# A change to a kernel

A Trainium2 kernel in raw Bass. Each change is traced through the code before it is run; then its result is given, and at the end why.

## The inputs

From the reference program:

~~~python
D_MODEL = 1024
BATCH = 1
SEQ = 256
DEPTH = 1
GRID_W = 64
N_Q_HEADS = 16
N_KV_HEADS = 4
HEAD_DIM = 64
ROPE_THETA = 10000.0
Q_BLOCK = 128
SSD_EXPAND = 2
D_INNER = SSD_EXPAND * D_MODEL
SSD_HEAD_DIM = 64
N_SSD_HEADS = D_INNER // SSD_HEAD_DIM
N_SSD_GROUPS = 4
D_STATE = 128
D_CONV = 5
CHUNK = 128
D_FF = 4 * D_MODEL
EPS = 1e-6
ATTN_Q_DIM = N_Q_HEADS * HEAD_DIM
ATTN_KV_DIM = N_KV_HEADS * HEAD_DIM
CONV_DIM = D_INNER + 2 * N_SSD_GROUPS * D_STATE
D_IN_PROJ = ATTN_Q_DIM + 2 * ATTN_KV_DIM + CONV_DIM + D_INNER + 2 * N_SSD_HEADS + 2 * D_MODEL
CHUNK_2 = 64
QBLK = 128
MIX_WIDTH = D_MODEL
DIFF_QK_DIM = 64
DIFF_V_DIM = 2 * DIFF_QK_DIM
DIFF_HEADS = (MIX_WIDTH // 2) // DIFF_V_DIM
SB_DIM = 64
SB_HEADS = (MIX_WIDTH // 2) // SB_DIM
NUM_BUCKETS = 32
MAX_DISTANCE = 128
D_FF_2 = ((8 * D_MODEL + 3 * 256 - 1) // (3 * 256)) * 256
DIFF_Q_COLS = DIFF_HEADS * 2 * DIFF_QK_DIM
DIFF_V_COLS = DIFF_HEADS * DIFF_V_DIM
SB_COLS = SB_HEADS * SB_DIM
def setup_inputs(seed=0):
    out = dict(first_inputs(seed))
    for name, value in second_inputs(seed + 1).items():
        if name != "x":
            out[name + "_2"] = value
    return out
def setup_inputs(seed=0):
    import zlib
    import numpy as np
    out = dict(_drawn_inputs(seed))
    spreads = {}
    factors = {'norm1_w': 8.0,
     'norm2_w': 5.201,
     'q_norm_w': 8.0,
     'k_norm_w': 8.0,
     'conv_b': 22.338,
     'ssd_D': 200.0,
     'ssd_norm_w': 25.11,
     'q_norm_w_2': 3.34,
     'k_norm_w_2': 3.428,
     'lambda_q1_2': 8.0,
     'lambda_k1_2': 6.873,
     'lambda_q2_2': 200.0,
     'diff_out_norm_w_2': 24.036,
     'lambda_k2_2': 64.0,
     'sb_out_norm_w_2': 26.501,
     'norm2_w_2': 8.0}
    for name, (base, spread) in spreads.items():
        noise = np.random.default_rng([zlib.crc32(name.encode()), seed]).standard_normal(out[name].shape)
        drawn = base * np.exp(spread * noise) if base else spread * noise
        out[name] = __import__('jax').numpy.asarray(drawn.astype(out[name].dtype))
    for name, factor in factors.items():
        out[name] = (out[name] * factor).astype(out[name].dtype)
    return out
~~~

## The kernel

This version passes the check below. Parts that the changes do not touch are left out, as marked.

~~~python
import concourse.bass as bass
from concourse import mybir
from contextlib import ExitStack
import numpy as np
T = 256
P = 128
NT = T // P
D = 1024
KD = D // P
NQ, NKV, HD = 16, 4, 64
DI = 2048
ND = DI // P
NH, NG = 32, 4
HG = NH // NG
# ... lines 15 to 20 left out
EPS = 1e-6
# ... lines 22 to 56 left out
TABS = (("ident", P), ("le", P), ("ge", P), ("gt", P), ("lt", P), ("ones", P), ("swap", P),
# ... lines 58 to 68 left out
def transformer_pair(nc, w_dram, x_dram, cols_dram, tabs_dram, tabs2_dram, out_dram):
# ... lines 70 to 75 left out
    def place(name, shape, dt, at=None):
        size = -(-4 * int(np.prod(shape[1:])) // 32) * 32
        if at is None:
            at = here[0]
            here[0] += size
        return nc.alloc_sbuf_tensor_at(name, shape, dt, offset=at)
# ... lines 82 to 85 left out
    mod = place("mod", [P, 48], f32)
    mscale = place("mscale", [P, 2 * KD], f32)
    root = place("root", [P, NT], f32)
    rcol = place("rcol", [P, NT], f32)
# ... lines 90 to 96 stand in the diff
    cols = place("cols", [P, NCOL], f32)
    tabs0 = here[0]
# ... lines 99 to 102 left out
    dec = place("dec", [P, NT, NH], f32)
    rq0 = here[0]
# ... lines 105 to 110 stand in the diff
    eb = place("eb", [P, 2 * 512], f32, A0 - 4 * KB)
    ind = place("ind", [P, 2 * NH], f32r, rq0)
# ... lines 113 to 126 left out
    btok = place("btok", [P, NT, NG * P], f32, A0 + 78 * KB)
# ... lines 128 to 131 left out
    sqx = place("sqx", [P, KD, T], f32, A0 + 54 * KB)
# ... lines 133 to 163 left out
    sqn = place("sqn", [P, KD, T], f32, A0 + 82 * KB)
# ... lines 165 to 188 left out
    def tab(name, rows=P):
        return tabs[0:rows, TSPAN[name][0]:TSPAN[name][1]]
# ... lines 191 to 197 left out
    with ctx:
        banks = [ctx.enter_context(nc.psum_tensor(f"bank{i}", [P, 512], f32)) for i in range(8)]
        gemm_bank, side = banks[:2], banks[2:]
# ... lines 201 to 208 left out
        def sem(name):
            return ctx.enter_context(nc.semaphore(name))
# ... lines 211 to 218 left out
        sq_done = sem("sq_done")
        ss_done = sem("ss_done")
        root_done = sem("root_done")
# ... lines 222 to 227 stand in the diff
        csil_done, modp_done, mod_done = sem("csil_done"), sem("modp_done"), sem("mod_done")
        dtf_done, dtt_done = sem("dtf_done"), sem("dtt_done")
# ... lines 230 to 281 left out
        USE = {"dt": 0}
# ... lines 283 to 334 left out
        def _(pool):
            steps = [0]
            def rope(n):
# ... lines 338 to 340 left out
                nc.gpsimd.tensor_tensor(out=rot2[:, n % 2, :], in0=rope_block(n), in1=tab("cos"),
                                        op=ALU.mult).then_inc(qcos_done, 1)
            def rotated(n):
                pool.wait_ge(qsin_done, n + 1)
                pool.wait_ge(qcos_done, n + 1)
                nc.gpsimd.tensor_tensor(out=rope_block(n), in0=rot1[:, n % 2, :], in1=rot2[:, n % 2, :],
                                        op=ALU.add).then_inc(qrot_done, 1)
# ... lines 348 to 358 left out
            def decayed(i):
# ... lines 360 to 364 left out
                nc.gpsimd.tensor_tensor(out=xd[:, :].rearrange("p (h d) -> p h d", d=HD), in0=x,
                                        in1=spread(w, 2, HD), op=ALU.mult).then_inc(xd_done, 1)
            def squares(i):
                g, t = i % NG, i // NG
                pool.wait_ge(ysq_done, i + 1)
                dst = sqs[:, t * P:(t + 1) * P]
                for j in range(4):
                    src = yt[:, i % 2, j * P:(j + 1) * P]
                    if g == 0 and j == 0:
                        ins = nc.gpsimd.tensor_copy(dst, src)
                    else:
# ... lines 376 to 379 left out
                        ins = nc.gpsimd.tensor_tensor(out=dst, in0=dst, in1=src, op=ALU.add)
                    if j < 3:
                        ins.then_inc(pool_step, 1)
                        steps[0] += 1
                    else:
                        ins.then_inc(sqs_done, 1)
# ... lines 386 to 405 left out
            for i in range(8):
                group_halves(i)
                if i == NG:
                    pool.wait_ge(segf_done, NG)
                    own_rows(1, 0)
                    pool.wait_ge(segb_done, NG)
# ... lines 412 to 421 left out
        def _(act):
            steps = [0]
            def step(ins):
                ins.then_inc(act_step, 1)
# ... lines 426 to 440 left out
            def both(u):
                return gemm_bank[u % 2][:, :]
# ... lines 443 to 452 stand in the diff
                buf = h32 if n == 0 else hn
                for b in range(KD):
                    act.wait_ge(hx_done, KD * n + b + 1)
                    if n == 0:
                        ins = nc.scalar.activation(hhi[:, b, :], buf[:, b, :], ACT.Identity,
                                                   bias=mod[:, b:b + 1], scale=mscale[:, b:b + 1])
                    elif n == 1:
                        ins = nc.scalar.activation(hhi[:, b, :], buf[:, b, :], ACT.Identity,
                                                   bias=mod[:, 24 * n + b:24 * n + b + 1])
                    else:
                        ins = nc.scalar.activation(hhi[:, b, :], buf[:, b, :], ACT.Copy)
                    ins.then_inc(h_done, 1)
            act.dma_start(cols[:, 0:KD], cols_dram[:, 0:KD]).then_inc(c_in, 16)
            act.dma_start(xres[:, :, :], x_dram).then_inc(x_in, 16)
# ... lines 467 to 470 left out
            nc.scalar.activation(csil[:, :], col("c", 0, KD), ACT.Silu).then_inc(csil_done, 1)
# ... lines 472 to 478 stand in the diff
            act.dma_start(tabs[:, P:NTAB], tabs_dram[:, P:NTAB]).then_inc(tabs_in, 16)
# ... lines 480 to 486 left out
            for i in range(6):
# ... lines 488 to 490 left out
                dst = (qt[:, 2 * i:2 * i + 2, :] if i < 4 else kvt[:, 2 * (i - 4):2 * (i - 4) + 2, :])
                nc.scalar.activation(dst.rearrange("p a t -> p (a t)"), both(USE["q"] + i), ACT.Copy)\
                  .then_inc(qkv_out, 1)
                if i < 5:
                    act.wait_ge(qkv_out, i + 1)
                    at = 2 + 2 * i if i < 4 else 0
                    nc.scalar.activation(sqq[:, at:at + 2, :], dst, ACT.Square).then_inc(qsq_done, 1)
                if i == 1:
# ... lines 499 to 501 left out
                    step(nc.scalar.activation(dte[:, :, :], dte[:, :, :], ACT.Exp, scale=-1.0))
# ... lines 503 to 563 left out
            def token_major(n):
                dst = btok[:, :, n * T:(n + 1) * T] if n < 2 else xtok[:, :, (n - 2) * T:(n - 1) * T]
# ... lines 566 to 569 left out
            for i in range(9):
# ... lines 571 to 581 left out
                if i < 8:
                    dst, u, s = zt[:, 2 * i:2 * i + 2, :], USE["z"] + i, z_out
                else:
                    dst, u, s = tat[:, 0:2, :], USE["ga"], ga_out
                nc.scalar.activation(dst.rearrange("p a t -> p (a t)"), both(u), ACT.Copy).then_inc(s, 1)
# ... lines 587 to 592 left out
            def iteration_exps(i):
# ... lines 594 to 602 left out
                nc.scalar.activation(yt[:, i % 2, :], side[4][:, :], ACT.Exp, scale=-1.0).then_inc(ebc_done, 1)
            def iteration_decays(i):
                act.wait_ge(late_done, 2 * i + 2)
                nc.scalar.activation(eb[:, :], eb[:, :], ACT.Exp, scale=-1.0).then_inc(eb_done, 1)
# ... lines 607 to 611 left out
            def iteration_parts(i):
                g, t = i % NG, i // NG
                act.wait_ge(yw_done, i + 1)
                nc.scalar.activation(yt[:, i % 2, :], yt[:, i % 2, :], ACT.Square).then_inc(ysq_done, 1)
# ... lines 616 to 618 left out
            def iteration_weights(i):
# ... lines 620 to 623 left out
                for h in range(HG):
                    nc.scalar.activation(kw_[:, h, :], cbf[:, :], ACT.Copy,
                                         scale=dtk[:, t, g * HG + h:g * HG + h + 1]).then_inc(kf_done, 1)
# ... lines 627 to 661 left out
            nc.scalar.activation(root[:, :], side[4][:, 0:NT], ACT.Sqrt, bias=epsc[:, 0:1],
                                 scale=1.0 / DI).then_inc(sroot_done, 1)
# ... lines 664 to 667 left out
                nc.scalar.activation(mghi[:, i, :], mg32[:, i % 2, :], ACT.Copy).then_inc(mgh_done, 1)
            for i in range(4):
# ... lines 670 to 676 stand in the diff
            def relu_chunk(i, turn=None):
                c = FIRST["m1"] + i
# ... lines 679 to 684 left out
                nc.scalar.activation(at_block(fhi, 2 * i, 2, turn, 2 * TURN), fr[:, i % 2, :], ACT.Square)\
# ... lines 686 to 690 left out
                    relu_chunk(i, turn)
            for i in range(16):
# ... lines 693 to 699 stand in the diff
                part, into = zm[:, 4 * k:4 * k + 4, :], sp2[:, 4 * k:4 * k + 4, :]
                step(nc.scalar.activation(into, part, ACT.Abs))
                after()
                step(nc.scalar.activation(into, into, ACT.Exp, scale=-1.0))
# ... lines 704 to 729 left out
            def out_squares(n):
# ... lines 731 to 734 left out
                nc.scalar.activation(ysq2[:, n % 2, :], bank[:, :], ACT.Square).then_inc(y2sq_done, 1)
# ... lines 736 to 740 left out
            def mixed_first(n):
                act.wait_ge(y2t_done, n + 1)
                if n < 2:
                    bank, dst, w = side[n], mdhi[:, 2 * n:2 * n + 2, :], sm2[:, 80:81]
                else:
                    bank, dst, w = side[2 + n], hhi[:, 2 * n:2 * n + 2, :], col("sow")
                nc.scalar.activation(dst.rearrange("p a t -> p (a t)"), bank[:, :], ACT.Identity,
                                     scale=w).then_inc(mxh_done, 1)
            for i in range(12):
# ... lines 750 to 802 left out
                dst = p2[:, 2 * i:2 * i + 2, :]
                nc.scalar.activation(dst.rearrange("p a t -> p (a t)"), both(USE["in2"] + i), ACT.Copy)\
                  .then_inc(in2_out, 1)
                if i < 4:
                    act.wait_ge(in2_out, i + 1)
                    nc.scalar.activation(sq2[:, 2 * i:2 * i + 2, :], dst, ACT.Square).then_inc(qsq_done, 1)
# ... lines 809 to 824 left out
            mixed_first(3)
            for i in range(2, 4):
# ... lines 827 to 833 stand in the diff
                split(c + AHEAD, turn)
                out_of(c, turn)
# ... lines 836 to 850 left out
        def _(dve):
            steps = [0]
            def step(ins):
                ins.then_inc(dve_step, 1)
# ... lines 855 to 866 left out
            def modulation(i):
# ... lines 868 to 876 left out
                for k in range(4):
# ... lines 878 to 881 left out
                    if kb == 0:
                        ins = nc.vector.tensor_scalar(a, w, csil[:, kb:kb + 1], None, ALU.mult)
                    else:
                        ins = nc.vector.scalar_tensor_tensor(out=a, in0=w, scalar=csil[:, kb:kb + 1],
                                                             in1=a, op0=ALU.mult, op1=ALU.add)
                    if k < 3:
                        step(ins)
                    else:
                        ins.then_inc(raw_used[r % RING], 1)
            def modulation_out(first, n, sums):
                dve.wait_ge(modp_done, sums)
                part = slice(first, first + n)
                nc.vector.tensor_tensor(out=mod[:, part], in0=side[5][:, part], in1=col("bada", first, n),
                                        op=ALU.add).then_inc(mod_done, 1)
            def scales(n):
                at = 8 + 24 * n
                dve.wait_ge(mod_done, 1 + 3 * n)
                nc.vector.scalar_tensor_tensor(out=mscale[:, KD * n:KD * n + KD],
# ... lines 900 to 913 stand in the diff
                            w = mscale[:, KD * n + b:KD * n + b + 1]
                        else:
                            w = col("n1w2" if n == 2 else "n2w2", b)
# ... lines 917 to 923 stand in the diff
                        dve.wait_ge(h_done, KD * n + a + 1)
                        if n < 2:
                            ins = nc.vector.scalar_tensor_tensor(
                                out=hlo[:, a, :], in0=buf[:, a, :], scalar=mod[:, 24 * n + a:24 * n + a + 1],
                                in1=hhi[:, a, :].bitcast(f32), op0=ALU.add, op1=ALU.subtract)
                        else:
                            ins = nc.vector.tensor_tensor(out=hlo[:, a, :], in0=buf[:, a, :],
                                                          in1=hhi[:, a, :].bitcast(f32), op=ALU.subtract)
                        ins.then_inc(hlo_done, 1)
            step(nc.vector.memset(epsc[:, :], EPS))
            step(nc.vector.memset(onec[:, :], 1.0))
            dve.wait_ge(csil_done, 1)
# ... lines 936 to 942 stand in the diff
            dve.wait_ge(cols_in, 16)
            step(nc.vector.tensor_scalar(qw8[:, 0:1], col("qw"), HD ** -0.5, None, ALU.mult))
# ... lines 945 to 949 left out
            for b in range(KD + 1):
                if b < KD:
                    dve.wait_ge(hx_done, b + 1)
                    scaled.append(step(nc.vector.tensor_scalar(
                        h0[:, b, :], h32[:, b, :], mscale[:, b:b + 1], mod[:, b:b + 1], ALU.mult, ALU.add)))
# ... lines 955 to 961 left out
            for i in range(6):
                split(FIRST["q"] + i + AHEAD)
                if i == 1:
                    modulation(ADA_FIRST)
                    dve.wait_ge(dtt_done, 1)
                    nc.vector.tensor_tensor(out=dtt[:, :, :], in0=side[4][:, 0:4 * NH].rearrange(
                        "p (t h) -> p t h", t=NT), in1=spread(col("dtb", 0, 2 * NH), 1, NT), op=ALU.add)\
                      .then_inc(dtb_done, 1)
                if i == 3:
                    dve.wait_ge(dtl_done, 1)
                    step(nc.vector.scalar_tensor_tensor(out=dtk[:, :, :], in0=dtt[:, :, :], scalar=0.0,
                                                        in1=dte[:, :, :], op0=ALU.max, op1=ALU.add))
                    after()
                    nc.vector.scalar_tensor_tensor(out=dta[:, :, :], in0=dtk[:, :, :], scalar=-1.0,
                                                   in1=spread(aneg[:, :], 1, NT), op0=ALU.mult, op1=ALU.mult)\
                      .then_inc(dta_done, 1)
            def head_norm(n, block_, w, bank):
                nc.vector.scalar_tensor_tensor(out=block_, in0=block_, scalar=w, in1=bank[:, 0:T],
                                               op0=ALU.mult, op1=ALU.mult).then_inc(qn_done, 1)
# ... lines 981 to 983 left out
            def rotation(n):
# ... lines 985 to 987 left out
                nc.vector.tensor_tensor(out=rot1[:, n % 2, :], in0=side[3 + n % 2][:, 0:T],
                                        in1=tab("sin"), op=ALU.mult).then_inc(qsin_done, 1)
            for i in range(12):
# ... lines 991 to 999 left out
                for k, tap in enumerate((0, 1, 3, 4)):
                    s = tap - CONV // 2
                    lo, hi = max(0, -s), min(T, T - s)
                    for m in range(2):
# ... lines 1004 to 1009 left out
                        ins = nc.vector.scalar_tensor_tensor(
                            out=o, in0=u[:, m * T + lo + s:m * T + hi + s],
                            scalar=col("convw", CONV * f + tap), in1=o, op0=ALU.mult, op1=ALU.add)
                        if k == 3 and m == 1:
                            ins.then_inc(conv_done, 1)
                        else:
                            last[m] = step(ins)
                if i == 0:
                    dve.wait_ge(qroot_done, 1)
                    nc.vector.reciprocal(rq[:, :, :], rqs[:, :, :]).then_inc(rq_done, 1)
# ... lines 1020 to 1028 left out
                    nc.vector.tensor_tensor(out=dec[:, 1, :], in0=dec[:, 1, :], in1=dtk[:, 1, NH:2 * NH],
                                            op=ALU.mult).then_inc(dec_done, 1)
                if i == 2:
                    dve.wait_ge(ident_in, 16)
                    dve.wait_ge(rqx_done, 1)
                    nc.vector.tensor_tensor(out=ind[:, :], in0=tab("ident")[:, 0:2 * NH],
                                            in1=tab("ident")[:, 2 * NH:4 * NH], op=ALU.add).then_inc(sel_done, 1)
                    dve.wait_ge(sel_done, 1)
                    nc.vector.tensor_reduce(dsel[:, :].rearrange("p (d h) -> p d h", d=2),
                                            ind[:, :].bitcast(f32).rearrange("p (d g h) -> p d h g", d=2, g=NG),
                                            AX.X, ALU.add).then_inc(sel_done, 1)
                    nc.vector.tensor_reduce(gsel[:, :], ind[:, :].bitcast(f32).rearrange(
                        "p (d g h) -> p g d h", d=2, g=NG), AX.XY, ALU.add, negate=True).then_inc(sel_done, 1)
                    dve.wait_ge(sel_done, 3)
                    nc.vector.tensor_copy(ngsel[:, :], gsel[:, :]).then_inc(sel_done, 1)
                    nc.vector.tensor_scalar(grp[:, :, :], tabs[:, 0:6 * HD].rearrange("p (a b) -> p a b", a=2), 0.0,
                                            None, ALU.mult).then_inc(sel_done, 1)
# ... lines 1046 to 1051 left out
            def normalised(h):
# ... lines 1053 to 1055 left out
                for t in range(NT):
                    nc.vector.tensor_scalar(prob[:, h % 4, t, :], prob[:, h % 4, t, :],
                                            srec[:, h % 4, t:t + 1], None, ALU.mult).then_inc(norm_done, 1)
# ... lines 1059 to 1082 left out
            def products_masked(i):
# ... lines 1084 to 1086 left out
                for dst, mask in ((cbf, "le"), (cbb, "ge")):
                    nc.vector.tensor_tensor(out=dst[:, :], in0=side[2][:, 0:P], in1=tab(mask),
                                            op=ALU.mult).then_inc(cbm_done, 1)
# ... lines 1090 to 1099 left out
            def decayed_products(i):
# ... lines 1101 to 1111 left out
                nc.vector.tensor_tensor(out=kw2, in0=kw2, in1=eb[:, :], op=ALU.mult).then_inc(w_done, 1)
            def outputs(i):
# ... lines 1114 to 1118 left out
                nc.vector.tensor_tensor(out=y, in0=side[3][:, :], in1=y, op=ALU.mult).then_inc(yor_done, 1)
                dve.wait_ge(yor_done, i + 1)
                dve.wait_ge(yd_done, i + 1)
                nc.vector.tensor_tensor(out=y, in0=side[5][:, :], in1=y, op=ALU.add).then_inc(ydr_done, 1)
# ... lines 1123 to 1129 left out
                nc.vector.tensor_tensor(out=y4, in0=y4, in1=zt[:, 4 * g:4 * g + 4, t * P:(t + 1) * P],
                                        op=ALU.mult).then_inc(yz_done, 1)
                dve.wait_ge(yz_done, i + 1)
                for j in range(4):
                    ins = nc.vector.tensor_scalar(yw[:, j * P:(j + 1) * P], y4[:, j, :],
# ... lines 1135 to 1137 left out
                    else:
                        ins.then_inc(yw_done, 1)
# ... lines 1140 to 1146 left out
            for k in range(12):
# ... lines 1148 to 1166 left out
                if 4 <= k < 8:
# ... lines 1168 to 1171 left out
                    nc.vector.tensor_tensor(out=part, in0=gemm_bank[(USE["ao"] + i) % 2][:, :], in1=part,
                                            op=ALU.mult).then_inc(ta_done, 1)
# ... lines 1174 to 1177 left out
            nc.vector.reciprocal(rcol[:, :], root[:, :]).then_inc(srcol_done, 1)
            dve.wait_ge(gs_out, 4)
            dve.wait_ge(srb_done, 1)
            nc.vector.tensor_tensor(out=gsd[:, :, :], in0=gsd[:, :, :], in1=spread(side[4][:, 0:T], 1, KD),
                                    op=ALU.mult).then_inc(gsr_done, 1)
            dve.wait_ge(gsr_done, 1)
            dve.wait_ge(ta_done, 4)
            for i in range(8):
# ... lines 1186 to 1188 left out
                nc.vector.tensor_tensor(out=so32[:, i % 2, :], in0=gemm_bank[(USE["so"] + i) % 2][:, 0:T],
                                        in1=gsd[:, i, :], op=ALU.mult).then_inc(so_out, 1)
                dve.wait_ge(so_out, i + 1)
                nc.vector.tensor_tensor(out=mg32[:, i % 2, :], in0=so32[:, i % 2, :], in1=tat[:, i, :],
                                        op=ALU.add).then_inc(mg_done, 1)
# ... lines 1194 to 1201 left out
            def add_block(u, half, b, gate):
                p = gemm_bank[u % 2][:, half * T:(half + 1) * T]
                if gate is None:
                    ins = nc.vector.tensor_tensor(out=xres[:, b, :], in0=p, in1=xres[:, b, :], op=ALU.add)
                else:
                    ins = nc.vector.scalar_tensor_tensor(out=xres[:, b, :], in0=p, scalar=gate,
                                                         in1=xres[:, b, :], op0=ALU.mult, op1=ALU.add)
                ins.then_inc(x_new, 1)
# ... lines 1210 to 1215 stand in the diff
                    add_block(USE["wo"] + i, m, b, mod[:, 16 + b:17 + b])
                if i == 0:
# ... lines 1218 to 1221 left out
            inverse_root(1)
            dve.wait_ge(sq_done, 2 * KD)
            dve.wait_ge(mgl_done, 8)
            normed(1)
            def squared_chunk(i, turn=None):
                split(FIRST["m1"] + i + AHEAD, turn)
                dve.wait_ge(fr_done, turned(i + 1, turn))
                nc.vector.tensor_tensor(out=ff[:, i % 2, :], in0=fr[:, i % 2, :], in1=fr[:, i % 2, :],
                                        op=ALU.mult).then_inc(ff_done, 1)
# ... lines 1231 to 1243 left out
            dve.wait_ge(mod_done, 6)
            for i in range(16):
# ... lines 1246 to 1251 stand in the diff
            normed(2)
            for k in range(2):
                step(nc.vector.tensor_tensor(out=sp2[:, 0, k * HD:(k + 1) * HD],
                                             in0=col("lq1" if k == 0 else "lq2", 0, HD),
                                             in1=col("lk1" if k == 0 else "lk2", 0, HD), op=ALU.mult))
            after()
            nc.vector.tensor_reduce(sm2[:, 0:2], sp2[:, 0, 0:2 * HD].rearrange("p (k d) -> p k d", k=2),
                                    AX.X, ALU.add).then_inc(lam_done, 1)
            step(nc.vector.tensor_scalar(qw8[:, 1:2], col("qw2"), HD ** -0.5, None, ALU.mult))
            step(nc.vector.tensor_scalar(sm2[:, 80:81], col("dow"), 1.0 - LAMBDA_INIT, None, ALU.mult))
            def map_logits(n):
# ... lines 1263 to 1266 left out
                step(nc.vector.tensor_tensor(out=lg[:, s, :], in0=scores_bank("map", n)[:, 0:3 * P],
                                             in1=bias2[:, h, :], op=ALU.add))
# ... lines 1269 to 1273 left out
            def map_difference(h):
# ... lines 1275 to 1277 left out
                step(nc.vector.reciprocal(r, sm2[:, 56 + 2 * s:60 + 2 * s]))
                after()
                step(nc.vector.tensor_scalar(sm2[:, 66 + 2 * s:68 + 2 * s], sm2[:, 66 + 2 * s:68 + 2 * s],
                                             sm2[:, 5:6], None, ALU.mult))
                after()
                for t, part in ((0, slice(0, P)), (1, slice(P, 3 * P))):
                    step(nc.vector.tensor_scalar(lg[:, s + 1, part], lg[:, s + 1, part],
                                                 sm2[:, 66 + 2 * s + t:67 + 2 * s + t], None, ALU.mult))
                after()
                for t, part in ((0, slice(0, P)), (1, slice(P, 3 * P))):
                    ins = nc.vector.scalar_tensor_tensor(
# ... lines 1289 to 1293 left out
                    else:
                        ins.then_inc(dat_done, 1)
            def stick_masked(h):
                dve.wait_ge(sz_done, h + 1)
                nc.vector.scalar_tensor_tensor(out=zm[:, h, :], in0=scores_bank("stick", h)[:, 0:3 * P],
                                               scalar=HD ** -0.5, in1=tab2("sbmask"), op0=ALU.mult,
                                               op1=ALU.add).then_inc(zm_done, 1)
            def softplus(k):
                dve.wait_ge(ln_done, k + 1)
                part = sp2[:, 4 * k:4 * k + 4, :].rearrange("p h t -> p (h t)")
                nc.vector.scalar_tensor_tensor(out=part, in0=zm[:, 4 * k:4 * k + 4, :].rearrange(
                    "p h t -> p (h t)"), scalar=0.0, in1=part, op0=ALU.max, op1=ALU.add).then_inc(sp_done, 1)
# ... lines 1306 to 1310 left out
            def out_sums(n):
                dve.wait_ge(y2sq_done, n + 1)
                if n < 2:
                    dst, k = sm2[:, 32 + 4 * n:36 + 4 * n], DH2
                else:
                    dst, k = sm2[:, 16 + 8 * (n - 2):24 + 8 * (n - 2)], SH2
                nc.vector.tensor_reduce(dst, ysq2[:, n % 2, :].rearrange("p (h d) -> p h d", h=k), AX.X,
                                        ALU.add).then_inc(y2ss_done, 1)
            def out_normed(k):
# ... lines 1320 to 1324 left out
                for t in range(NT):
                    r = sm2[:, s + heads * t:s + heads * (t + 1)]
                    dst = ytk[:, t, 512 * k:512 * (k + 1)].rearrange("p (h d) -> p h d", h=heads)
                    src = banks_[t][:, :].rearrange("p (h d) -> p h d", h=heads)
                    nc.vector.tensor_tensor(out=dst, in0=src, in1=spread(r, 2, 512 // heads),
                                            op=ALU.mult).then_inc(y2_done, 1)
# ... lines 1331 to 1346 left out
            def map_part(i):
                for j in range(2):
# ... lines 1349 to 1352 left out
                    nc.vector.tensor_tensor(out=part, in0=gemm_bank[(USE["out2"] + 2 * i + j) % 2][:, :],
                                            in1=part, op=ALU.add).then_inc(xpart_done, 1)
            dve.wait_ge(tabs2_in, 16)
            for i in range(12):
# ... lines 1357 to 1392 left out
                if i == 4:
                    dve.wait_ge(qroot_done, 2)
                    nc.vector.reciprocal(rq[:, :, 0:16], rqs[:, :, 0:16]).then_inc(rq_done, 1)
# ... lines 1396 to 1423 left out
            map_part(1)
            mixed_second(2)
# ... lines 1426 to 1431 stand in the diff
                    for m in range(2):
                        add_block(USE["out2"] + 2 * i + j, m, 4 * i - 8 + 2 * j + m, None)
                    if j == 0:
                        split(FIRST["out2"] + i + AHEAD)
            inverse_root(3)
            normed(3)
            def gated_chunk(i, turn=None):
# ... lines 1439 to 1442 left out
                nc.vector.tensor_tensor(out=ff[:, i % 2, 0:T], in0=gemm_bank[(USE["gu"] + i) % 2][:, T:2 * T],
                                        in1=fr[:, i % 2, 0:T], op=ALU.mult).then_inc(ff_done, 1)
# ... lines 1445 to 1453 left out
            done = 0
            for i in range(SIZE["dn"]):
                split(FIRST["dn"] + i + AHEAD)
                while done < KD and (22 * (done + 1) - 1) // CB <= i:
                    dve.wait_ge(gemm_done, FIRST["dn"] + i + 1)
                    nc.vector.tensor_tensor(out=oute[:, done, :], in0=gemm_bank[(USE["dn"] + done) % 2][:, 0:T],
                                            in1=xres[:, done, :], op=ALU.add).then_inc(res_done, 1)
                    done += 1
        @block.tensor
        def _(pe):
            def mm(out, lhsT, rhs, start=True, stop=True):
                return nc.tensor.matmul(out, lhsT, rhs, start=start, stop=stop)
# ... lines 1466 to 1490 left out
            def first_pair(name, hi, lo, made, before):
# ... lines 1492 to 1494 left out
                for kb in range(KD):
                    pe.wait_ge(made, before + kb + 1)
                    for m in range(2):
# ... lines 1498 to 1510 stand in the diff
                    repeated = bass.AP(tensor=one.tensor, offset=one.offset, ap=[list(one.ap[0]), [0, P]])
                    last = mm(side[4][:, t * P:(t + 1) * P], repeated, tab("ident"))
                last.then_inc(s, 1)
# ... lines 1514 to 1519 left out
                last.then_inc(modp_done, 1)
# ... lines 1521 to 1527 stand in the diff
            spread_roots(rcol, rb_done)
# ... lines 1529 to 1539 left out
            for i in range(6):
                pairs(("q", "q", "q", "q", "k", "v")[i], i if i < 4 else 0, hhi, hlo)
                if i == 0:
                    pe.wait_ge(dtf_done, 1)
                    for t in range(NT):
                        last = nc.tensor.transpose(side[4][:, 2 * NH * t:2 * NH * (t + 1)],
                                                   dtf[0:2 * NH, t * P:(t + 1) * P],
                                                   tab("ident", 2 * NH)[:, 0:2 * NH])
                    last.then_inc(dtt_done, 1)
                if i == 4:
                    pe.wait_ge(dta_done, 1)
                    pe.wait_ge(tabs_in, 16)
                    mm(side[5][:, 0:NH], tab("gt"), dta[:, 0, 0:NH])
                    mm(side[5][:, NH:2 * NH], tab("lt"), dta[:, 1, NH:2 * NH]).then_inc(dsum_done, 1)
# ... lines 1554 to 1573 left out
            def swap(n):
# ... lines 1575 to 1579 left out
                mm(side[3 + n % 2][:, 0:T], tab("swap"), rope_block(n)).then_inc(swap_done, 1)
# ... lines 1581 to 1668 left out
            def products(i):
# ... lines 1670 to 1673 left out
                mm(side[2][:, 0:P], xcv[:, ND + g, tok], xcv[:, ND + NG + g, tok]).then_inc(cb_done, 1)
# ... lines 1675 to 1755 left out
            for i in range(8):
# ... lines 1757 to 1762 left out
                if i == 0:
                    pe.wait_ge(srcol_done, 1)
                    spread_roots(rcol, srb_done)
            for i in range(4):
# ... lines 1767 to 1771 left out
                    pe.wait_ge(mod_done, 4)
                    modulation(10)
# ... lines 1774 to 1786 stand in the diff
                else:
                    pairs("m1", i, hhi, hlo)
# ... lines 1789 to 1793 left out
            def long_sums(name, nkb, made, per):
                for i in range(SIZE[name]):
                    c = FIRST[name] + i
                    arrived(c)
                    for b in range(CB):
# ... lines 1799 to 1801 left out
                            bank_free(u)
                        if m == 0 and kb % per == 0:
# ... lines 1804 to 1815 stand in the diff
                    kind, n = order[j - 2]
                    s, at, per = read[kind]
# ... lines 1818 to 1830 left out
            def stick_sums(h):
# ... lines 1832 to 1834 left out
                mm(o[:, 0:T], tab("ge"), sp2[:, h, 0:T], True, False)
                mm(o[:, P:T], tab("ones"), sp2[:, h, T:3 * P], False, True)
                mm(o[:, T:3 * P], tab("ge"), sp2[:, h, T:3 * P]).then_inc(cs_done, 1)
# ... lines 1838 to 1957 left out
            def half_sums(i, hi, lo, first):
                c = FIRST["out2"] + i
                arrived(c)
                for b in range(CB):
# ... lines 1962 to 1966 left out
                        bank_free(u)
                    last = product(c, b, gemm_bank[u % 2][:, (m % 2) * T:(m % 2 + 1) * T], hi, lo, first + kb,
# ... lines 1969 to 1977 stand in the diff
            mixed_feature_major(0)
            mixed_feature_major(1)
# ... lines 1980 to 1987 left out
            half_sums(1, mdhi, mdlo, 0)
            mixed_feature_major(2)
# ... lines 1990 to 1999 stand in the diff
                else:
# ... lines 2001 to 2005 left out
def constants():
# ... lines 2007 to 2016 left out
    put("ones", np.ones((P, P)))
# ... lines 2018 to 2051 left out
    one = {k: v[0] for k, v in a.items() if k not in ("c", "rel_bias_2")}
# ... lines 2053 to 2107 left out
~~~

## The check

Each version is built for the chip and then run in the instruction-level simulator with its race detector on. The run must end, and the outputs must be finite and agree with the reference within bounds. A version can fail by a data race, a semaphore race, a deadlock, NaN or inf, wrong values, a read of memory that it has not written, or a refusal by the build. The simulator fills memory that was never written with NaN and refuses most reads of bytes that still belong to an earlier tile.

## Change 1, to the kernel above

~~~diff
--- before.py
+++ after.py
@@ -90,7 +90,6 @@
     qw8 = place("qw8", [P, 2], f32)
     epsc = place("epsc", [P, 1], f32)
     onec = place("onec", [P, 1], f32)
-    gsel = place("gsel", [P, NG], f32)
     hhi = place("hhi", [P, KD, T], f32r)
     hlo = place("hlo", [P, KD, T], f32r)
     xres = place("xres", [P, KD, T], f32)
@@ -105,6 +104,7 @@
     rq = place("rq", [P, NT, 20], f32)
     rqs = place("rqs", [P, NT, 20], f32)
     grp = place("grp", [P, 2, 3 * HD], f32r)
+    gsel = place("gsel", [P, NG], f32)
     ngsel = place("ngsel", [P, NG], f32r)
     acc = place("acc", [P, 2, 512], f32)
     A0 = here[0]
@@ -222,6 +222,8 @@
         rcol_done = sem("rcol_done")
         rb_done = sem("rb_done")
         rbc_done = sem("rbc_done")
+        run_done = sem("run_done")
+        inv_done = sem("inv_done")
         hx_done = sem("hx_done")
         h_done = sem("h_done")
         hlo_done = sem("hlo_done")
@@ -443,10 +445,13 @@
             def squares_of(n, b):
                 if n > 0:
                     act.wait_ge(x_new, KD * (n - 1) + b + 1)
-                dst = sqx if n == 0 else sqn
-                nc.scalar.activation(dst[:, b, :], xres[:, b, :], ACT.Square).then_inc(sq_done, 1)
-            def root_of(n):
-                act.wait_ge(ss_done, n + 1)
+                if n == 0:
+                    ins = nc.scalar.activation(sqx[:, b, :], xres[:, b, :], ACT.Square)
+                else:
+                    ins = nc.scalar.activation(sqn[:, b, :], xres[:, b, :], ACT.Square, scale=D ** -0.5)
+                ins.then_inc(sq_done, 1)
+            def root_of_x():
+                act.wait_ge(ss_done, 1)
                 nc.scalar.activation(root[:, :], side[4][:, 0:NT], ACT.Sqrt, bias=epsc[:, 0:1],
                                      scale=1.0 / D).then_inc(root_done, 1)
             def first_parts(n):
@@ -472,7 +477,7 @@
             act.wait_ge(x_in, 16)
             for b in range(KD):
                 squares_of(0, b)
-            root_of(0)
+            root_of_x()
             act.wait_ge(rb_done, 1)
             nc.scalar.activation(rbs[:, :], side[4][:, 0:T], ACT.Copy).then_inc(rbc_done, 1)
             split(0)
@@ -670,7 +675,6 @@
                 split(FIRST["wo"] + i + AHEAD)
                 squares_of(1, 2 * i)
                 squares_of(1, 2 * i + 1)
-            root_of(1)
             act.wait_ge(mod_done, 5)
             first_parts(1)
             act.dma_start(tabs2[:, :], tabs2_dram).then_inc(tabs2_in, 16)
@@ -693,7 +697,6 @@
                 split(FIRST["m2"] + i + AHEAD)
                 if i % 2:
                     squares_of(2, i // 2)
-            root_of(2)
             first_parts(2)
             def softplus_exponentials(k):
                 act.wait_ge(zm_done, 4 * k + 4)
@@ -827,7 +830,6 @@
                 split(FIRST["out2"] + i + AHEAD)
                 for b in range(4 * i - 8, 4 * i - 4):
                     squares_of(3, b)
-            root_of(3)
             first_parts(3)
             def silu_chunk(i, turn=None):
                 c = FIRST["gu"] + i
@@ -900,14 +902,21 @@
                                                in0=mod[:, at:at + KD], scalar=1.0,
                                                in1=col("n1w" if n == 0 else "n2w", 0, KD),
                                                op0=ALU.add, op1=ALU.mult).then_inc(mod_done, 1)
+            RUN = {1: 5, 2: 6, 3: 3}
+            def running_square(n, b):
+                dve.wait_ge(sq_done, KD * n + b + 1)
+                done = sum(RUN[j] for j in range(1, n)) + b
+                if b > 1:
+                    dve.wait_ge(run_done, done - 1)
+                nc.vector.tensor_tensor(out=sqn[:, 0, :], in0=sqn[:, b, :], in1=sqn[:, 0, :], op=ALU.add)\
+                  .then_inc(run_done, 1)
             def inverse_root(n):
-                dve.wait_ge(root_done, n + 1)
-                if n > 0:
-                    dve.wait_ge(rb_done, n)
-                nc.vector.reciprocal(rcol[:, :], root[:, :]).then_inc(rcol_done, 1)
+                dve.wait_ge(ss_done, n + 1)
+                nc.gpsimd.tensor_scalar(sqn[:, 1, :], sqn[:, 0, :], EPS, -0.5, ALU.add, ALU.pow)\
+                  .then_inc(inv_done, 1)
             def normed(n):
                 buf = hn
-                dve.wait_ge(rb_done, n + 1)
+                dve.wait_ge(inv_done, n)
                 for b in range(KD + 1):
                     if b < KD:
                         if n < 2:
@@ -917,7 +926,7 @@
                         if b == 0 and n < 2:
                             dve.wait_ge(mod_done, 2 + 3 * n)
                         nc.vector.scalar_tensor_tensor(out=buf[:, b, :], in0=xres[:, b, :], scalar=w,
-                                                       in1=side[4][:, 0:T], op0=ALU.mult, op1=ALU.mult)\
+                                                       in1=sqn[:, 1, :], op0=ALU.mult, op1=ALU.mult)\
                           .then_inc(hx_done, 1)
                     if b > 0:
                         a = b - 1
@@ -936,7 +945,8 @@
             for i in range(4):
                 modulation(i)
             dve.wait_ge(x_in, 16)
-            inverse_root(0)
+            dve.wait_ge(root_done, 1)
+            nc.vector.reciprocal(rcol[:, :], root[:, :]).then_inc(rcol_done, 1)
             modulation(4)
             for i in range(5, ADA_FIRST):
                 modulation(i)
@@ -1210,6 +1220,8 @@
             dve.wait_ge(mod_done, 3)
             for i in range(4):
                 split(FIRST["wo"] + i + AHEAD)
+                for b in range(max(1, 2 * i - 2), 2 * i):
+                    running_square(1, b)
                 dve.wait_ge(gemm_done, FIRST["wo"] + i + 1)
                 for m in range(2):
                     b = 2 * i + m
@@ -1246,6 +1258,8 @@
                 split(FIRST["m2"] + i + AHEAD)
                 if i % 2:
                     b = i // 2
+                    if b >= 2:
+                        running_square(2, b - 1)
                     dve.wait_ge(gemm_done, FIRST["m2"] + i + 1)
                     add_block(USE["m2"] + b, 0, b, mod[:, 40 + b:41 + b])
             inverse_root(2)
@@ -1426,6 +1440,9 @@
             mixed_second(3)
             split(FIRST["out2"] + 1 + AHEAD)
             for i in range(2, 4):
+                if i == 3:
+                    for b in range(1, 4):
+                        running_square(3, b)
                 for j in range(2):
                     s, n = ((half_done, i + 1), (gemm_done, FIRST["out2"] + i + 1))[j]
                     dve.wait_ge(s, n)
@@ -1498,13 +1515,20 @@
                         last = product(c, m * KD + kb, gemm_bank[u % 2][:, m * T:(m + 1) * T], hi, lo, kb,
                                        kb == 0 and m == 0, kb == KD - 1 and m == 1)
                 last.then_inc(gemm_done, 1)
-            def block_squares(n, b):
-                pe.wait_ge(sq_done, KD * n + b + 1)
+            def block_squares(b):
+                pe.wait_ge(sq_done, b + 1)
                 for t in range(NT):
-                    last = mm(side[4][:, t:t + 1], (sqx if n == 0 else sqn)[:, b, t * P:(t + 1) * P],
+                    last = mm(side[4][:, t:t + 1], sqx[:, b, t * P:(t + 1) * P],
                               onec[:, :], b == 0 and t == 0, b == KD - 1 and t == NT - 1)
                 if b == KD - 1:
                     last.then_inc(ss_done, 1)
+            def mean_square(n, run, rest):
+                pe.wait_ge(run_done, run)
+                mm(side[4][:, 0:T], tab("ones"), sqn[:, 0, :], True, False)
+                for b in rest:
+                    pe.wait_ge(sq_done, KD * n + b + 1)
+                    last = mm(side[4][:, 0:T], tab("ones"), sqn[:, b, :], False, b == KD - 1)
+                last.then_inc(ss_done, 1)
             def spread_roots(column, s):
                 for t in range(NT):
                     one = column[:, t:t + 1]
@@ -1521,7 +1545,7 @@
             pe.wait_ge(dve_step, 2)
             modulation(0)
             for b in range(KD):
-                block_squares(0, b)
+                block_squares(b)
             modulation(1)
             pe.wait_ge(ident_in, 16)
             pe.wait_ge(rcol_done, 1)
@@ -1774,13 +1798,7 @@
                 if i == 0:
                     pe.wait_ge(ydr_done, 8)
                     modulation(9)
-                else:
-                    block_squares(1, 2 * i - 2)
-                    block_squares(1, 2 * i - 1)
-            block_squares(1, 6)
-            block_squares(1, 7)
-            pe.wait_ge(rcol_done, 2)
-            spread_roots(rcol, rb_done)
+            mean_square(1, 5, (6, 7))
             for i in range(PEELED):
                 if i == 0:
                     first_pair("m1", hhi, hlo, hlo_done, KD)
@@ -1804,12 +1822,8 @@
                             pe.wait_ge(flo_done, made + kb // per + 1)
                         last = product(c, b, gemm_bank[u % 2][:, 0:T], fhi, flo, kb, kb == 0, kb == nkb - 1)
                     last.then_inc(gemm_done, 1)
-                    if name == "m2" and i % 2 == 0 and i > 0:
-                        block_squares(2, i // 2 - 1)
             long_sums("m2", FF1 // P, 0, 2)
-            block_squares(2, KD - 1)
-            pe.wait_ge(rcol_done, 3)
-            spread_roots(rcol, rb_done)
+            mean_square(2, 11, (7,))
             def pool_free(order, read, kind, n):
                 j = order.index((kind, n))
                 if j >= 2:
@@ -1969,9 +1983,6 @@
                                    kb == 0, kb == 3)
                     if b == 7:
                         last.then_inc(half_done, 1)
-                        if i == 3:
-                            for k in range(4):
-                                block_squares(3, k)
                 last.then_inc(gemm_done, 1)
             pe.wait_ge(dmax_done, 2 * DH2)
             pe.wait_ge(zm_done, SH2)
@@ -1990,10 +2001,7 @@
             mixed_feature_major(3)
             half_sums(2, hhi, hlo, 4)
             half_sums(3, hhi, hlo, 4)
-            for b in range(4, KD):
-                block_squares(3, b)
-            pe.wait_ge(rcol_done, 4)
-            spread_roots(rcol, rb_done)
+            mean_square(3, 14, (4, 5, 6, 7))
             for i in range(PEELED):
                 if i == 0:
                     first_pair("gu", hhi, hlo, hlo_done, 3 * KD)
~~~

### Trace

**Step 1. The diff, hunk by hunk.**
- `gsel` moves from before `hhi` to between `grp` and `ngsel`, with the same shape [P, NG].
- New semaphores `run_done` and `inv_done`.
- `squares_of`: for n > 0 it squares with scale D ** -0.5 into `sqn`. `root_of(n)` becomes `root_of_x()`, and the calls for n = 1, 2, 3 are gone.
- DVE gains `running_square(n, b)`, which adds into `sqn[:, 0, :]`. `inverse_root(n)` now issues `nc.gpsimd.tensor_scalar` from `sqn[:, 0, :]` into `sqn[:, 1, :]`. `normed` waits on `inv_done` and reads `sqn[:, 1, :]`.
- The n = 0 reciprocal is written inline after a wait on `root_done`.
- Calls to `running_square` go into the wo, m2 and out2 loops.
- PE: `block_squares` stays only for n = 0. `mean_square` writes `side[4][:, 0:T]` and increments `ss_done`. The later `spread_roots(rcol, rb_done)` calls and `rcol_done` waits are gone.

**Step 2. The move of `gsel`.** It takes 16 bytes, rounded to 32. From `hhi` to `grp` every address drops by 32; `ngsel`, `acc` and A0 stay where they were. `ind` at `rq0` takes 2 * 32 * 4 = 256 bytes, and `rq` and `rqs` take 2 * 20 * 4 = 160 each, so `ind` ends inside `rqs`. `gsel` lies beyond both of them and beyond `grp` (1536 bytes), so the write of `gsel` from `ind` touches disjoint bytes. `eb` at A0 - 4 KB is exactly `acc`, which has 4096 bytes and ends at A0, as before. The move is harmless.

**Step 3. The n = 0 path.** ACT squares into `sqx`; PE's `block_squares(b)` waits `sq_done` at b + 1 and increments `ss_done` to 1. ACT waits `ss_done` 1, takes the root and increments `root_done`. DVE waits `root_done` 1 and makes `rcol`. PE waits `rcol_done` 1 and spreads it, and `rb_done` 1 releases ACT's copy. Each wait has its producer. `rcol_done` now reaches only 1, and the removed waits at 2, 3 and 4 went with their increments.

**Step 4. Do the counts of `run_done` agree?**
n = 1: `range(max(1, 2 * i - 2), 2 * i)` is empty at i = 0, then 1, then 2 and 3, then 4 and 5: five adds, which matches RUN[1] = 5 and `mean_square(1, 5, (6, 7))`. At i = 1, b = 1, the wait is `sq_done` >= 10. ACT reaches it after `x_new` 2, which `add_block` gives at i = 0. For b = 2, done = 2 and the wait is `run_done` >= 1, the preceding add. For b = 5 it is 4.
n = 2: b from 2 to 7 adds 1 to 6, six adds, so 11. For b = 6, done is 5 + 6 = 11 and the wait is 10.
n = 3: adds 1, 2, 3 make 14. At b = 3, done is 14 and the wait is 13. The `sq_done` waits there are 26 to 28, from squares of blocks 0 to 3, fed by `add_block` at i = 2.
The counters hold.

**Step 5. `mean_square`.** PE waits `run_done` 5, then multiplies `tab("ones")` by `sqn[:, 0, :]` with start True, then by blocks 6 and 7 after `sq_done` 15 and 16, the last with stop. The output is 256 fp32 columns of one bank. The opening matmul carries the start flag, so old bits do not matter. The last increments `ss_done` to 2, and to 3 and 4 later. The result, the mean square on every partition, sits in `side[4][:, 0:T]`. Who reads it? That is the next step.

**Step 6. `inverse_root(n)`.** The lines are:
`dve.wait_ge(ss_done, n + 1)`
`nc.gpsimd.tensor_scalar(sqn[:, 1, :], sqn[:, 0, :], EPS, -0.5, ALU.add, ALU.pow)` with `.then_inc(inv_done, 1)`.
Is the source the mean square? It is not. `sqn[:, 0, :]` holds, per partition, the sum of blocks 0 to 5 (n = 1), 0 to 6 (n = 2) or 0 to 3 (n = 3). No printed line copies `side[4]` into it. The matmul over partitions is consumed by nothing: `normed` now takes `in1=sqn[:, 1, :]`. The value used is (one partition's partial sum of x²/D + EPS) ** -0.5, short by the sum over 128 partitions, which would be roughly a factor of ten too large and different on each partition. The legality of the operands is no bar by itself: both are in SBUF, so the Trainium skill's rule that GpSimd has no PSUM access is kept.

**Step 7. Which engine does that instruction run on, and what orders it?** The wait on `ss_done` is `dve.wait_ge`, so it holds the Vector queue. The instruction is `nc.gpsimd`, so it belongs to the Pool engine. The Trainium skill says each engine has its own instruction stream and program counter, and that engines run in parallel and synchronise only through semaphores. A wait on the Vector queue therefore does not hold a Pool instruction. No `pool.wait_ge` on `ss_done`, `run_done` or `sq_done` is added anywhere in the diff.

The accesses on the same bytes for n = 1 are:
- ACT writes `sqn[:, 0, :]` and `sqn[:, 1, :]` by `squares_of(1, 0)` and `squares_of(1, 1)`.
- DVE reads `sqn[:, 1, :]` at b = 1 and in `normed(1)`, and reads and writes `sqn[:, 0, :]` at b = 1 to 5.
- PE reads `sqn[:, 0, :]` in `mean_square`.
- Pool reads `sqn[:, 0, :]` and writes `sqn[:, 1, :]`.

Pool's read against DVE's adds has no semaphore path from `run_done` to Pool. Pool's write of `sqn[:, 1, :]` against ACT's square of block 1 and DVE's read of it at b = 1 has none either. For n = 2 the Pool instruction is likewise unordered after `squares_of(2, 0)`, `squares_of(2, 1)` and the six adds, and its write is unordered against the reads that `normed(1)` makes of the same bytes. Some of Pool's left-out instructions might wait for later events, but those of `_(pool)` that are printed concern the rope, the decays and the SSD squares, none of them on these semaphores. Three such instructions follow one another on Pool with nothing between them in the printed code.

**Step 8. Could `inv_done` hide the fault or hang?** `normed(n)` waits `inv_done` >= n. If Pool runs all three early, the counts are met early and DVE reads stale `sqn[:, 1, :]`; there is no hang in that reading. How a Pool instruction written inside the `block.vector` function is placed, or whether the builder refuses it, is not shown, and the Trainium skill does not say. If Pool never fetched it, `inv_done` would stay 0 and DVE would stop in `normed(1)`. That remains a lesser possibility.

**Step 9. Remaining places.** `squares_of(2, b)` overwrites `sqn` after `x_new` 8 + b + 1, which DVE gives after `normed(1)` has read block 1 on the same queue; ACT and DVE are ordered there, and PE's read precedes `ss_done`, on which DVE waited. `side[4]` in `mean_square(1)` follows `run_done` 5, given by DVE after its read of `side[4]` for `gsd`. What else lies over `sqn` at A0 + 82 KB is left out in part and decides nothing further.

**Step 10. Forecast.** Two faults stand. The Pool instruction has no ordering with the ACT, DVE and PE accesses of `sqn[:, 0, :]` and `sqn[:, 1, :]`, so the race detector would meet that during the run. Wrong values, certain if the run reached the end, come from reading the partial sums in place of `side[4]`; they are judged only at the end. The race is expected first, with a deadlock or a refusal, from the placement of a Pool instruction in the Vector function, as the alternatives.

Verdict before the run: it fails with a data race (chance of passing: 3 in 100).

### Result

The version was refused by the build.

~~~text
AssertionError: tensor_scalar on nc.gpsimd: op0=add and op1=pow must each be one of bypass, add, subtract, mult, max, min, is_equal, is_gt, is_ge, is_le, is_lt, the Pool engine's TENSOR_SCALAR op set (neuron-cc: NCC_IXCG966 "Instruction engine check failed (Pool)"; a bit-vector op pair is a Vector-engine-only form there, NCC_IBIR766). not_equal and the bit-vector ops run on nc.vector.tensor_scalar; divide, pow, mod and abs_max on neither engine's tensor_scalar
  line 2113, in kernel: transformer_pair(nc, *args, out)
  line 852, in transformer_pair: @block.vector
  line 1234, in _: inverse_root(1)
  line 915, in inverse_root: nc.gpsimd.tensor_scalar(sqn[:, 1, :], sqn[:, 0, :], EPS, -0.5, ALU.add, ALU.pow)\
~~~

## Trying a fix

The message refuses `tensor_scalar on nc.gpsimd` for `op1=pow`; `add` is in Pool's set. Its frames are line 915 in `inverse_root`, reached from `inverse_root(1)` at line 1234 inside the Vector block opened at line 852. The change wrote `ALU.add, ALU.pow` there, and the message rules `pow` out on `nc.vector.tensor_scalar` too, so changing the engine alone cannot help. No other printed line uses `pow`. Steps 6 and 7 hold beside it: the source lacks the sum over partitions, and Pool waits for nothing. A repair must form 1 / sqrt(mean + EPS) from `side[4][:, 0:T]`, with its writers ordered. ACT can read PSUM, has `epsc` and `Sqrt`; DVE has `reciprocal`. `root_done` joins them, as at n = 0, and keeps the result in `sqn[:, 1, :]`.

~~~diff
--- before.py
+++ after.py
@@ -451,4 +451,8 @@
                     ins = nc.scalar.activation(sqn[:, b, :], xres[:, b, :], ACT.Square, scale=D ** -0.5)
                 ins.then_inc(sq_done, 1)
+            def root_of(n):
+                act.wait_ge(ss_done, n + 1)
+                nc.scalar.activation(sqn[:, 1, :], side[4][:, 0:T], ACT.Sqrt,
+                                     bias=epsc[:, 0:1]).then_inc(root_done, 1)
             def root_of_x():
                 act.wait_ge(ss_done, 1)
@@ -676,4 +680,5 @@
                 squares_of(1, 2 * i)
                 squares_of(1, 2 * i + 1)
+            root_of(1)
             act.wait_ge(mod_done, 5)
             first_parts(1)
@@ -698,4 +703,5 @@
                 if i % 2:
                     squares_of(2, i // 2)
+            root_of(2)
             first_parts(2)
             def softplus_exponentials(k):
@@ -831,4 +837,5 @@
                 for b in range(4 * i - 8, 4 * i - 4):
                     squares_of(3, b)
+            root_of(3)
             first_parts(3)
             def silu_chunk(i, turn=None):
@@ -912,7 +919,6 @@
                   .then_inc(run_done, 1)
             def inverse_root(n):
-                dve.wait_ge(ss_done, n + 1)
-                nc.gpsimd.tensor_scalar(sqn[:, 1, :], sqn[:, 0, :], EPS, -0.5, ALU.add, ALU.pow)\
-                  .then_inc(inv_done, 1)
+                dve.wait_ge(root_done, n + 1)
+                nc.vector.reciprocal(sqn[:, 1, :], sqn[:, 1, :]).then_inc(inv_done, 1)
             def normed(n):
                 buf = hn
~~~

No `pow` and no Pool instruction remains. `run_done`, then `ss_done`, puts ACT's root after DVE's read of block 1; `root_done` and `inv_done` order the rest, with counts 2 to 4 and 1 to 3. The mean now includes all partitions, already scaled by 1/D. The main risk is placement left out of print: `sqn[:, 1, :]` now lives through `normed`, where `hn` might overlap it, and the moved `gsel` might meet another tensor. Chance of passing: 72 in 100.

The patched version passed the check.

The pass confirms that the refusal, the missing partition sum and the unordered Pool access are gone; no hunk was tested alone, and the patched version was not run on a chip. The patch cures the fault. It gives up the one-instruction root: ACT's `Sqrt` and Vector's `reciprocal` share it. The forecast's "no Pool instruction remains" is false: `rope` and `squares` still issue `nc.gpsimd` instructions; only the one in `inverse_root` went. Its placement risks were guesses at left-out lines.

## Why change 1 failed

The deciding rule is the builder's, as its message gives it: both ALU ops of a `tensor_scalar` must belong to the op set of the engine that issues it, whatever memory its operands lie in. Before the change these lines met no such limit, because ACT took the root with `ACT.Sqrt` and Vector inverted it with `nc.vector.reciprocal(rcol[:, :], root[:, :])`, which names no ALU op. The check is made while the kernel is being built, at the first call, so no run of this version took place.

On a chip. The build refuses this version, so no program exists and nothing reaches a chip.

The trace in hindsight. Step 6 left a gap. Its finding on the operands' memory is true, but it closed the legality of the Pool line with "The legality of the operands is no bar by itself: both are in SBUF". That tested the memory of the operands and never the two ALU ops for that engine. The other `tensor_scalar` calls whose ops are printed are on Vector and use only mult or add, so this op was new to the kernel's printed lines. Checking each new op against the engine's op set, before any question of ordering, would have shown the refusal.

Step 8 allowed a refusal, but for the placement of a Pool instruction in the Vector function. The message objects to the op and not to the placement.

The wrong values of step 6 follow from the printed lines; the race of step 7 rests also on left-out Pool lines and on the placement that step 8 leaves open. Neither was run, since the build comes first, so the forecast of step 10, a data race first, was wrong. The patched version has neither: ACT writes `sqn[:, 1, :]` from `side[4][:, 0:T]` after `ss_done`, and Vector inverts it after `root_done`.

To carry over. When a change adds an elementwise instruction, gives one a new ALU op or moves one to another engine, check each op against the set its engine accepts for that instruction, as well as the operands' memory, before weighing races or values. `pow` is refused in `tensor_scalar` on Pool and on Vector alike.
